# A change to a kernel

A Trainium2 kernel in raw Bass. Each change is traced through the code before it is run; then its result is given, and at the end why.

## The inputs

From the reference program:

~~~python
D_MODEL = 1024
BATCH = 1
SEQ = 512
DEPTH = 1
GRID_W = 64
CTX_LEN = 256
D_CONV = 512
CONV_W = 3
D_RWKV = 512
HEAD_SIZE = 64
N_RWKV_HEADS = D_RWKV // HEAD_SIZE
D_MIX = D_CONV + D_RWKV
D_DECAY_LORA = 64
D_AAA_LORA = 64
D_GATE_LORA = 128
COL_SIZES = (D_CONV, D_CONV, D_CONV, D_RWKV, D_RWKV, D_RWKV, D_GATE_LORA, D_DECAY_LORA, D_DECAY_LORA, D_AAA_LORA, D_AAA_LORA)
COL_SPLITS = (512, 1024, 1536, 2048, 2560, 3072, 3200, 3264, 3328, 3392)
D_IN_PROJ = 3 * D_CONV + 3 * D_RWKV + D_GATE_LORA + 2 * D_DECAY_LORA + 2 * D_AAA_LORA
N_KEYS = 128
N_EXPERTS = N_KEYS * N_KEYS
PEER_HEADS = 8
PEER_TOPK = 16
D_QUERY = 256
D_HALF = D_QUERY // 2
PEER_CHUNK = 128
NORM_EPS = 1e-6
LNX_EPS = 64e-5
kernel_name = 'hybrid_conv_rwkv7_peer_dit_layer'
_drawn_inputs = setup_inputs
def setup_inputs(seed: int = 0) -> dict:
    key = jax.random.key(seed)
    ks = jax.random.split(key, 25)
    L, D = DEPTH, D_MODEL
    def nrm(k, shape, s):
        return jax.random.normal(k, shape, jnp.float32) * s
    return {
        'x': nrm(ks[0], (BATCH, SEQ, D), 1.0),
        'c': nrm(ks[1], (BATCH, D), 1.0),
        'ctx': nrm(ks[2], (BATCH, CTX_LEN, D), 1.0),
        'c_ctx': nrm(ks[3], (D,), 1.0),
        'w_mod': nrm(ks[4], (L, D, 6 * D), 0.5 * D ** -0.5),
        'b_mod': nrm(ks[5], (L, 6 * D), 0.01),
        'norm_gains': 1.0 + nrm(ks[6], (L, 4, D), 0.05),
        'w_in': nrm(ks[7], (L, D, D_IN_PROJ), D ** -0.5),
        'w_out': nrm(ks[8], (L, D_MIX, D), D_MIX ** -0.5),
        'conv_w': nrm(ks[9], (L, CONV_W, D_CONV), CONV_W ** -0.5),
        'tshift_mu': jax.random.uniform(ks[10], (L, 2, 3, D_RWKV), jnp.float32, 0.0, 0.5),
        'decay_w0': jax.random.uniform(ks[11], (L, 2, D_RWKV), jnp.float32, -6.0, 0.0),
        'decay_w2': nrm(ks[12], (L, 2, D_DECAY_LORA, D_RWKV), 0.5 * D_DECAY_LORA ** -0.5),
        'iclr_a0': nrm(ks[13], (L, 2, D_RWKV), 0.5),
        'iclr_a2': nrm(ks[14], (L, 2, D_AAA_LORA, D_RWKV), 0.5 * D_AAA_LORA ** -0.5),
        'gate_w2': nrm(ks[15], (L, D_GATE_LORA, D_RWKV), D_GATE_LORA ** -0.5),
        'k_k': 0.85 + nrm(ks[16], (L, D_RWKV), 0.05),
        'k_a': 1.0 + nrm(ks[17], (L, D_RWKV), 0.05),
        'r_k': nrm(ks[18], (L, N_RWKV_HEADS, HEAD_SIZE), 0.1),
        'lnx_g': 1.0 + nrm(ks[19], (L, D_RWKV), 0.05),
        'lnx_b': nrm(ks[20], (L, D_RWKV), 0.01),
        'peer_wq': nrm(ks[21], (L, D, PEER_HEADS * D_QUERY), D ** -0.5),
        'peer_subkeys': nrm(ks[22], (L, PEER_HEADS, 2, N_KEYS, D_HALF), D_HALF ** -0.5),
        'peer_u': nrm(ks[23], (L, N_EXPERTS, D), D ** -0.5),
        'peer_v': nrm(ks[24], (L, N_EXPERTS, D), D ** -0.5),
    }
def setup_inputs(seed=0):
    import zlib
    import numpy as np
    out = dict(_drawn_inputs(seed))
    spreads = {}
    factors = {'lnx_b': 5.396}
    for name, (base, spread) in spreads.items():
        noise = np.random.default_rng([zlib.crc32(name.encode()), seed]).standard_normal(out[name].shape)
        drawn = base * np.exp(spread * noise) if base else spread * noise
        out[name] = __import__('jax').numpy.asarray(drawn.astype(out[name].dtype))
    for name, factor in factors.items():
        out[name] = (out[name] * factor).astype(out[name].dtype)
    return out
~~~

## The kernel

This version passes the check below. Parts that the changes do not touch are left out, as marked.

~~~python
import concourse.bass as bass
from concourse import mybir
from contextlib import ExitStack
F32 = mybir.dt.float32
U32 = mybir.dt.uint32
ALU = mybir.AluOpType
ACT = mybir.ActivationFunctionType
AX = mybir.AxisListType
P = 128
D = 1024
KT = D // P
T = 512
TC = 256
TT = T + TC
NT = T // P
# ... lines 16 to 18 left out
PAIRS = 4
C = 64
# ... lines 21 to 27 left out
HEADS = 8
# ... lines 29 to 48 left out
def _layer(nc, stack, x, c, ctx_in, c_ctx, w_mod, b_mod, norm_gains, w_in, w_out, conv_w, tshift_mu,
           decay_w0, decay_w2, iclr_a0, iclr_a2, gate_w2, k_k, k_a, r_k, lnx_g, lnx_b,
           peer_wq, peer_subkeys, peer_u, peer_v, out):
    ARENA = 51200
    arena = stack.enter_context(nc.sbuf_tensor("arena", [P, ARENA], F32))
    psum = [stack.enter_context(nc.psum_tensor(f"bank{i}", [P, 512], F32)) for i in range(8)]
    class Cut:
        def __init__(self, at, end=ARENA):
            self.at, self.end = at, end
        def __call__(self, *shape):
            n = 1
            for s in shape:
                n *= s
            a = arena[:, self.at:self.at + n]
            self.at += n
            assert self.at <= self.end, (self.at, self.end)
            if len(shape) == 2:
                a = a.rearrange("p (a b) -> p a b", b=shape[1])
            elif len(shape) == 3:
                a = a.rearrange("p (a b c) -> p a b c", b=shape[1], c=shape[2])
            elif len(shape) == 4:
                a = a.rearrange("p (a b c d) -> p a b c d", b=shape[1], c=shape[2], d=shape[3])
            return a
    def sem(name):
        return stack.enter_context(nc.semaphore(name))
    keep = Cut(0)
    ident = keep(P)
    xn = keep(NT, D)
# ... lines 77 to 83 left out
    silu_col = keep(KT, 2)
    yconv = keep(PAIRS, T)
    bonus = keep(PAIRS, T)
    gate = keep(PAIRS, T)
    pc_all = keep(2 * PAIRS, NCH)
    KEEP_END = keep.at
    cut = Cut(KEEP_END)
# ... lines 91 to 109 left out
    cut = Cut(s3)
# ... lines 111 to 140 left out
    cut = Cut(KEEP_END)
# ... lines 142 to 157 left out
    Yb = cut(NXC, 2, 2, DH)
    cut = Cut(ARENA - 2048)
# ... lines 160 to 170 stand in the diff
    YT = h2T.rearrange("p a b -> p (a b)").rearrange("p (i c) -> p i c", c=P)
# ... lines 172 to 190 stand in the diff
    oh = cut(TOPK, NCAND)
    v16 = cut(2, TOPK)
# ... lines 193 to 207 left out
    acts = cut(2, TOPK)
    gel = cut(2, TOPK)
# ... lines 210 to 220 stand in the diff
    kr_dram = nc.dram_tensor("kr_scratch", [2 * PAIRS, P, NCH * P], F32, kind="Internal").ap()
    vs_dram = nc.dram_tensor("vs_scratch", [PAIRS, P, NCH * P], F32, kind="Internal").ap()
    s_c = sem("cond_loaded")
    s_prow = sem("param_rows_loaded")
    s_x = [sem(f"latents_loaded{i}") for i in range(NT)]
# ... lines 226 to 251 left out
    s_spill = sem("spilled")
# ... lines 253 to 270 left out
    s_rb = [sem(f"state_read_split{d}") for d in range(2)]
    s_y1 = [sem(f"y_from_state{d}") for d in range(2)]
    s_c2 = [sem(f"chunk_applied{d}") for d in range(2)]
    s_tm = [sem(f"state_decayed{d}") for d in range(2)]
    s_st = [sem(f"state_written{d}") for d in range(2)]
    s_y2 = [sem(f"y_from_chunk{d}") for d in range(2)]
# ... lines 277 to 286 stand in the diff
    s_ha = sem("head_norm_scalar")
    s_yt = sem("y_transposed")
    s_yv = sem("y_affine")
    s_yg = sem("y_gated")
    s_op = sem("mixer_output")
    s_n1 = sem("norm1_scalar")
    s_m1 = sem("norm1_vector")
    s_h2 = sem("h2_rows")
# ... lines 295 to 307 stand in the diff
    s_tk = sem("experts_chosen")
    s_ex = sem("probabilities_raised")
# ... lines 310 to 321 left out
    s_pass_sp, s_pass_dve, s_pass_pool = sem("sync_passed"), sem("vector_passed"), sem("pool_passed")
# ... lines 323 to 325 left out
    wmod_v = w_mod[0].rearrange("(p k) n -> p k n", k=KT)
    win_v = w_in[0].rearrange("(k p) n -> p k n", p=P)
    def credit(engine, semaphore, n):
        engine.sem_inc(semaphore, n)
    def apart(engine, passed):
        engine.sem_inc(passed, 1)
    W1, W2 = [psum[0], psum[2]], [psum[1], psum[3]]
    C1, C2 = [psum[4], psum[6]], [psum[5], psum[7]]
# ... lines 334 to 354 left out
    NVC = VC["x", LV - 1]
    NPL = 2
# ... lines 357 to 362 stand in the diff
        do(0, 1, (0, 0), True)
        do(0, 2, (0, 1), True)
        with engine.Fori(1, PAIRS) as p:
# ... lines 366 to 369 left out
    def sync4(sp):
        sp.wait_ge(s_done3, PAIRS + 1)
        def do(p, b, chain, first):
            n = 3 * p + b
            for d in range(2):
# ... lines 375 to 377 left out
                if not first:
                    apart(sp, s_pass_sp)
                    sp.wait_ge(s_c1[d], 12 * (p - 1) + 4 * b + 4)
                    apart(sp, s_pass_sp)
                sp.dma_start(BKs[:, d].rearrange("p a b -> p (a b)"), bk_dram[2 * p + d][:, src]).then_inc(s_bkl[d], 16)
# ... lines 383 to 388 stand in the diff
        def put(i):
            n[0] += 1
            i.then_inc(s_mask, 1)
            pool.wait_ge(s_mask, n[0])
        for d in range(2):
            put(nc.gpsimd.memset(msk_e[:, d], 1.0))
# ... lines 395 to 413 left out
        for d in range(2):
            for l in range(6):
                s = 1 << l
                v = lvl[:, d, l].rearrange("p (n w) -> p n w", w=2 * s)
                put(nc.gpsimd.affine_select(out=v, in_=v, compare_op=ALU.is_ge, fill=0.0, base=s - 1 + d * s,
                                            pattern=[[2 * s, P // (2 * s)], [0, 2 * s]], channel_multiplier=-1))
        return n[0]
    def pool4(pool):
# ... lines 422 to 427 stand in the diff
                pool.wait_ge(s_vc[d], NVC * n + VC["go"])
                nc.gpsimd.tensor_tensor(ZZ[:, d], NBD[:, d], bcast(lvl[:, d, 0], ALL, ALL), ALU.mult).then_inc(s_zt[d], 1)
                pool.wait_ge(s_zt[d], 2 * n + 1)
                nc.gpsimd.tensor_tensor(ZZ[:, d], ZZ[:, d], bcast(ident, ALL, ALL), ALU.add).then_inc(s_pl[d], 1)
# ... lines 432 to 434 left out
                nc.gpsimd.tensor_tensor(XX[:, d], XX[:, d], bcast(ident, ALL, ALL), ALU.add).then_inc(s_pl[d], 1)
        steps4(pool, do, lambda: None)
    def scalar4(act):
        def copies(cp, cb, i, which):
            for d in range(2):
# ... lines 440 to 442 left out
                if which == 0:
                    act.wait_ge(s_rb[d], 12 * cp + 4 * cb + i + 1)
# ... lines 445 to 449 left out
                nc.scalar.activation(Yb[LOW, xc, d, which, :], src[LOW, DH:P], ACT.Identity).then_inc([s_y1, s_y2][which][d], 1)
        def chain_part(chain, i, first):
# ... lines 452 to 454 left out
            if i == 0 and cb == 1 and not first:
# ... lines 456 to 461 stand in the diff
                act.wait_ge(s_mk[d], NMK * n + MK["bkT"])
                nc.scalar.activation(BKT[:, d], v3(W1[d][:, :]), ACT.Identity).then_inc(s_ac[d], 1)
            for d in range(2):
# ... lines 465 to 468 left out
                nc.scalar.activation(v3(SV[:, b, d]), v3(W2[d][:, :]), ACT.Identity).then_inc(s_ac[d], 1)
# ... lines 470 to 478 stand in the diff
                    act.wait_ge(s_c2[d], 12 * (p - 1) + 4 * b + 4)
                nc.scalar.activation(v3(QQ[:, b, d]), v3(W2[d][:, :]), ACT.Identity).then_inc(s_ac[d], 1)
# ... lines 481 to 484 left out
    def vector4(dve):
        def split(cp, cb, i):
            for d in range(2):
                dve.wait_ge(s_c1[d], 12 * cp + 4 * cb + i + 1)
                nc.vector.tensor_tensor(RB[:, d], C1[d][:, 0:P], mix_diag, ALU.mult).then_inc(s_rb[d], 1)
            if (cb, i) == (2, 3):
                return
            for d in range(2):
# ... lines 493 to 496 left out
                nc.vector.scalar_tensor_tensor(TMPS[:, d], v3(SV[:, cb, d])[:, ci], pc_all[:, 2 * cp + d, c:c + 1],
                                               v3(KVP[:, cb, d])[:, ci], ALU.mult, ALU.add).then_inc(s_tm[d], 1)
# ... lines 499 to 515 left out
        def total(cp):
            for d in range(2):
                dve.wait_ge(s_y1[d], 8 * cp + 8)
                dve.wait_ge(s_y2[d], 8 * cp + 8)
            nc.vector.tensor_reduce(ysum[:, cp], Yb.rearrange("p x d s v -> p x v d s"), AX.XY, ALU.add).then_inc(s_ys, 1)
        def do(p, b, chain, first):
# ... lines 522 to 530 left out
            for d in range(2):
# ... lines 532 to 537 left out
                nc.vector.tensor_tensor(v3(LE[:, b, d])[HIGH], g[HIGH], bcast(msk_e[:, d], HIGH, ALL), ALU.mult).then_inc(s_vc[d], 1)
# ... lines 539 to 545 left out
            for l in range(LV):
                for d in range(2):
                    dve.wait_ge(s_mk[d], NMK * n + MK["a", l])
                    nc.vector.tensor_tensor(AA[:, d], v3(W1[d][:, :]), bcast(lvl[:, d, l + 1], ALL, ALL), ALU.mult).then_inc(s_vc[d], 1)
                if chain and l < NB:
                    split(*chain, l)
                for d in range(2):
                    if l < LV - 1:
                        dve.wait_ge(s_mk[d], NMK * n + MK["z", l])
                        nc.vector.tensor_tensor(ZZ[:, d], v3(W2[d][:, :]), ZZ[:, d], ALU.add).then_inc(s_vc[d], 1)
                    dve.wait_ge(s_mk[d], NMK * n + MK["x", l])
                    nc.vector.tensor_tensor(XX[:, d], v3(W1[d][:, :]), XX[:, d], ALU.add).then_inc(s_vc[d], 1)
# ... lines 558 to 567 left out
    def tensor4(pe):
        def read_state(cp, cb, i, first):
            for d in range(2):
# ... lines 571 to 574 left out
                if not (first and yc == 0):
                    pe.wait_ge(s_y1[d], yc)
                if not (first and cb == 0 and i == 0):
                    pe.wait_ge(s_rb[d], 12 * cp + 4 * cb + i)
# ... lines 579 to 581 left out
        def apply_chunk(cp, cb, i, first):
            for d in range(2):
                ci = ITEMS[d][i]
                pe.wait_ge(s_rb[d], 12 * cp + 4 * cb + i + 1)
                if i == 0:
                    pe.wait_ge(s_ac[d], NAC * (3 * cp + cb) + AC["q"])
                yc = 8 * cp + max(4 * (cb - 1) + i, 0)
# ... lines 589 to 594 stand in the diff
            m.then_inc(s, 1)
        def do(p, b, chain, first):
# ... lines 597 to 606 left out
            for d in range(2):
                pe.wait_ge(s_ac[d], NAC * n + AC["vT"])
                four(lambda i: nc.tensor.matmul(W1[d][:, P * i:P * i + P], BKT[:, d, i], v3(SV[:, b, d])[:, i],
                                                start=True, stop=True), s_mk[d])
                pe.wait_ge(s_krl[2 * b + d], 32 * p + 32)
                four(lambda i: nc.tensor.matmul(W2[d][:, P * i:P * i + P], BKs[LOW, d, i], v3(LE[:, b, d])[LOW, i],
                                                start=True, stop=True), s_mk[d])
            for d in range(2):
# ... lines 615 to 624 stand in the diff
                        pe.wait_ge(s_ac[d], NAC * n + AC["m"])
                    else:
                        pe.wait_ge(s_vc[d], NVC * n + VC["x", l - 1])
# ... lines 628 to 633 stand in the diff
                    if l < LV - 1:
# ... lines 635 to 647 left out
                apply_chunk(PAIRS - 1, 2, i, False)
# ... lines 649 to 677 stand in the diff
    def scalar5(act):
        y = ysum.rearrange("p a x v -> p (a x) v")
        act.wait_ge(s_hn, 2)
        nc.scalar.activation(ysq.rearrange("p a x v -> p (a x) v"), y, ACT.Square).then_inc(s_ha, 1)
        act.wait_ge(s_hn, 3)
        nc.scalar.activation(st5[:, 32:64], st5[:, 32:64], ACT.Sqrt, bias=eps[:, 2:3], scale=1.0 / DH).then_inc(s_ha, 1)
        for p in range(PAIRS):
            for b in range(2):
                act.wait_ge(s_yt, 2 * p + b + 1)
                bank = v3(psum[2 * p + b][:, :])
                for rows, cols in ((LOW, slice(DH, P)), (HIGH, slice(0, DH))):
                    o = yrw[rows, p, 256 * b:256 * b + 256].rearrange("p (i c) -> p i c", c=DH)
                    i = nc.scalar.activation(o, bank[rows, :, cols], ACT.Identity, bias=par[rows, p, LNX_B:LNX_B + 1],
                                             scale=par[rows, p, LNX_G:LNX_G + 1])
                i.then_inc(s_yv, 1)
        n = [0]
# ... lines 694 to 699 stand in the diff
                if n[0]:
# ... lines 701 to 723 stand in the diff
            n[0] += 1
            i.then_inc(s_hn, 1)
# ... lines 726 to 732 stand in the diff
        put(nc.vector.tensor_tensor(y, y, st5[:, 0:32].unsqueeze(2).broadcast_to([P, 32, DH]), ALU.subtract))
        dve.wait_ge(s_ha, 1)
        put(nc.vector.tensor_reduce(st5[:, 32:64], ysq.rearrange("p a x v -> p (a x) v"), AX.X, ALU.add))
        dve.wait_ge(s_ha, 2)
        put(nc.vector.reciprocal(st5[:, 32:64], st5[:, 32:64]))
        dve.wait_ge(s_yz, 1)
# ... lines 739 to 807 stand in the diff
            for k in range(KT):
                a = (yconv if k < PAIRS else yrw)[:, k % PAIRS, P * t:P * t + P]
                for h in range(2):
# ... lines 811 to 844 stand in the diff
    def tiles6(engine, body, tail):
        body(0, True)
        with engine.Fori(1, NT) as t:
            body(t, False)
        tail()
    def sync6(sp):
        with sp.Fori(0, NT) as t:
            sp.wait_ge(s_fv, 4 * t + 8)
# ... lines 853 to 859 stand in the diff
            ring, table, sems, used = [(U, peer_u[0], s_u, s_dot), (V, peer_v[0], s_v, s_mm)][kind]
            if not (first and hi == 0 and j < RING):
                pool.wait_ge(used, NSL * g + j + 1 - RING)
            apart(pool, s_pass_pool)
# ... lines 864 to 866 left out
        def body(t, first):
            for h in range(HEADS):
                g = t * HEADS + h
                pool.wait_ge(s_tk, g + 1)
# ... lines 871 to 876 stand in the diff
        def tail():
            for j in range(NSL):
# ... lines 879 to 885 stand in the diff
        def diags(g, hp):
            for j in range(NSL):
                if not (isinstance(g, int) and g == 0 and j < 4):
                    act.wait_ge(s_mm, NSL * g + j - 3)
                nc.scalar.activation(diag[:, j % 4], ident, ACT.Identity, scale=wts[:, hp % 2, j:j + 1]).then_inc(s_dg, 1)
        def exps(g):
# ... lines 892 to 894 left out
            nc.scalar.activation(prob, top, ACT.Exp, bias=ntop[:, 0:1], accum_out=psum_[:, 0:1]).then_inc(s_ex, 1)
        def finish(t):
            act.wait_ge(s_mm, NSL * HEADS * (t + 1))
            act.wait_ge(s_fv, 4 * t + 4)
            nc.scalar.activation(fsq[:, 0:512], PO[0][:, :], ACT.Square, accum_out=fst[:, 0:1]).then_inc(s_fa, 1)
            act.wait_ge(s_fa, 3 * t + 1)
# ... lines 901 to 909 stand in the diff
                if h == 0:
# ... lines 911 to 916 stand in the diff
                act.wait_ge(s_tk, g + 1)
                if h < HEADS - 2:
                    stage_scores(t, h + 2)
                else:
                    stage_scores(t + 1, h + 2 - HEADS)
# ... lines 922 to 932 left out
    def vector6(dve):
        NL = LINKS
        def topk(g, hp, first):
# ... lines 936 to 941 left out
            dve.wait_ge(s_scs, g + 1)
# ... lines 943 to 960 left out
            at = 0
# ... lines 962 to 989 left out
        def finish(t):
            dve.wait_ge(s_fa, 3 * t + 2)
            nc.vector.tensor_tensor(fst[:, 2:3], fst[:, 0:1], fst[:, 1:2], ALU.add).then_inc(s_fv, 1)
# ... lines 993 to 1001 left out
            nc.vector.tensor_tensor(ot, ot, xn[:, t, :], ALU.add).then_inc(s_fv, 1)
# ... lines 1003 to 1027 left out
    def tensor6(pe):
        def experts(g, hp, first):
            for j in range(NSL):
                pe.wait_ge(s_dg, NSL * g + j + 1)
                pe.wait_ge(s_v[j % RING], 32 * g + 16 * (j // RING) + 16)
                for h in range(2):
# ... lines 1034 to 1042 stand in the diff
                    experts(g - 1, h - 1, first)
                elif not first:
                    experts(g - 1, HEADS - 1, False)
        tiles6(pe, body, lambda: experts(NT * HEADS - 1, HEADS - 1, False))
# ... lines 1047 to 1050 left out
    def _(sp):
        sp.dma_start(cc[:, 0, :], c[0].rearrange("(p k) -> p k", k=KT)).then_inc(s_c, 16)
        sp.dma_start(cc[:, 1, :], c_ctx.rearrange("(p k) -> p k", k=KT)).then_inc(s_c, 16)
        sp.dma_start(prow[0:16, :], b_mod[0, 0:2048].rearrange("(r q) -> r q", q=P)).then_inc(s_prow, 16)
        sp.dma_start(prow[16:24, :], norm_gains[0, 0].rearrange("(r q) -> r q", q=P)).then_inc(s_prow, 16)
        rows = [tshift_mu[0, 0, 0], tshift_mu[0, 0, 1], tshift_mu[0, 0, 2],
# ... lines 1057 to 1062 left out
        for i in range(8):
            if i >= 3:
                sp.wait_ge(s_mod, i - 2)
            sp.dma_start([wm, wm2, wm3][i % 3], wmod_v[:, :, 256 * i:256 * i + 256]).then_inc(s_wm[i % 3], 16)
            if i == 0:
                for t in range(NT):
                    sp.dma_start(xn[:, t, :], x_v[t]).then_inc(s_x[t], 16)
# ... lines 1070 to 1074 left out
        def lora_loads(p):
            for d in range(2):
                sp.dma_start(lora[DH * d:DH * d + DH, 0, 0, :],
                             decay_w2[0, d, :, bass.ds(p * P, P)]).then_inc(s_lora, 16)
                sp.dma_start(lora[DH * d:DH * d + DH, 0, 1, :],
                             iclr_a2[0, d, :, bass.ds(p * P, P)]).then_inc(s_lora, 16)
            sp.dma_start(gw, gate_w2[0, :, bass.ds(p * P, P)]).then_inc(s_lora, 16)
        def pair_loads(p, first):
            for j, base in enumerate((16, 12, 20)):
                sp.wait_ge(s_pj, 3 * p + j + 1)
                sp.dma_start(wring[:, j], win_v[:, :, bass.ds(base * P + p * P, P)]).then_inc(s_w[j], 16)
# ... lines 1086 to 1089 left out
        def spills(p):
            sp.wait_ge(s_vs, 2 * p + 2)
            sp.dma_start(vs_dram[p], VSb.rearrange("p a b -> p (a b)")).then_inc(s_spill, 16)
            for d in range(2):
                sp.wait_ge(s_bk, 2 * p + d + 1)
                sp.dma_start(bk_dram[2 * p + d], BKb[:, d].rearrange("p a b -> p (a b)")).then_inc(s_spill, 16)
                sp.dma_start(kr_dram[2 * p + d], KRb[:, d].rearrange("p a b -> p (a b)")).then_inc(s_spill, 16)
# ... lines 1097 to 1104 left out
        with sp.Fori(1, PAIRS) as q:
            for j, base in enumerate((4, 8, 0)):
                sp.wait_ge(s_pj, 3 * (q + PAIRS) + j + 1)
                apart(sp, s_pass_sp)
                sp.dma_start(wring[:, j], win_v[:, :, bass.ds(base * P + q * P, P)]).then_inc(s_w[j], 16)
        sp.wait_ge(s_spill, 16 * 5 * PAIRS)
# ... lines 1111 to 1113 left out
    def _(pool):
        n = [0]
        def put(i, done=s_const):
            n[0] += 1
            i.then_inc(done, 1)
            pool.wait_ge(done, n[0])
# ... lines 1120 to 1125 left out
        put(nc.gpsimd.affine_select(out=ident, in_=ident, compare_op=ALU.not_equal, fill=1.0, base=0,
                                    pattern=[[-1, P]], channel_multiplier=1))
# ... lines 1128 to 1139 left out
    def _(act):
# ... lines 1141 to 1143 left out
        for i in range(NTC + NT):
# ... lines 1145 to 1152 left out
            nc.scalar.activation(sq, src, ACT.Square, accum_out=ssq[:, i:i + 1]).then_inc(s_ssq, 1)
        act.wait_ge(s_ssq, NTC + NT)
        nc.scalar.activation(rstd[:, 0:6], ssq[:, 0:6], ACT.Sqrt, bias=eps[:, 0:1], scale=1.0 / D).then_inc(s_ssq, 1)
# ... lines 1156 to 1172 left out
        nc.scalar.activation(lo_a[:, 0:TC], psum[3][:, 0:TC], ACT.Identity).then_inc(s_pe, 1)
        act.wait_ge(s_pj, 3)
        nc.scalar.activation(lo_g, psum[4][:, 0:T], ACT.Sigmoid).then_inc(s_pe, 1)
        def pair(p, first):
# ... lines 1177 to 1197 left out
            nc.scalar.activation(kraw[:, CO:CO + TC], psum[1][:, 0:TC], ACT.Identity).then_inc(s_pe, 1)
# ... lines 1199 to 1202 left out
            nc.scalar.activation(rraw[:, 1:1 + T], psum[2][:, 0:T], ACT.Identity).then_inc(s_pe, 1)
            act.wait_ge(s_sh, 3 * p + 1)
            nc.scalar.activation(sqk, kS, ACT.Square, scale=pp[:, K_K:K_K + 1]).then_inc(s_kk, 1)
# ... lines 1206 to 1210 left out
            nc.scalar.activation(vraw[:, CO:CO + TC], psum[4][:, 0:TC], ACT.Identity).then_inc(s_pe, 1)
# ... lines 1212 to 1214 left out
            if not first:
                act.wait_ge(s_spill, 16 * 5 * p)
# ... lines 1217 to 1235 left out
    def _(dve):
# ... lines 1237 to 1267 left out
        def pair(p, first):
# ... lines 1269 to 1303 left out
            def products(d):
# ... lines 1305 to 1322 left out
                at = C - 1 if d == 0 else 0
# ... lines 1324 to 1348 left out
        def rows(a):
# ... lines 1350 to 1461 left out
        if a.dtype.kind in "iu":
# ... lines 1463 to 1472 left out
~~~

## The check

Each version is built for the chip and then run in the instruction-level simulator with its race detector on. The run must end, and the outputs must be finite and agree with the reference within bounds. A version can fail by a data race, a semaphore race, a deadlock, NaN or inf, wrong values, a read of memory that it has not written, or a refusal by the build. The simulator fills memory that was never written with NaN and refuses most reads of bytes that still belong to an earlier tile.

## Change 1, to the kernel above

~~~diff
--- before.py
+++ after.py
@@ -160,11 +160,15 @@
     msk_e = cut(2, P)
     msk_o = cut(2, P)
     lvl = cut(2, 6, P)
+    cut = Cut(41984, ARENA - 2048)
+    wmr = cut(KT, 256)
+    silb = cut(KT, P)
+    rows = cut(4, D)
+    g1row, sh2row, a2row, g2row = (rows[:, i, :] for i in range(4))
     cut = Cut(KEEP_END + 8192)
     H2N = cut(NT, D)
     SC = arena[:, KEEP_END:KEEP_END + (NT + 1) * 2048].rearrange("p (t h k) -> p t h k", h=2 * HEADS, k=KEYS)
     brow = arena[:, KEEP_END:KEEP_END + 7 * D]
-    silb = arena[:, KEEP_END + 7 * D:KEEP_END + 8 * D].rearrange("p (k q) -> p k q", q=P)
     ysq = H2N.rearrange("p a b -> p (a b)")[:, 2048:4096].rearrange("p (a x v) -> p a x v", x=NXC, v=DH)
     assert cut.at == KEEP_END + 8192 + 4096
     h2T = cut(KT, T)
@@ -172,19 +176,15 @@
     U = cut(RING, D)
     V = cut(RING, D)
     wo = U
-    wmr = V.rearrange("p a b -> p (a b)").rearrange("p (s k n) -> p s k n", s=2, k=KT)
+    wqA = V.rearrange("p s (k n) -> p s k n", k=KT)
     late = cut.at
-    yrw = cut(PAIRS, T)
-    g1row = cut(D)
-    a2row = cut(D)
-    sh2row = cut(D)
     tmp5 = cut(D)
-    g2row = cut(D)
     st5 = cut(96)
+    yrw = arena[:, ARENA - 2048:].rearrange("p (a b) -> p a b", b=T)
     sh5 = arena[:, KEEP_END:KEEP_END + D]
-    cut = Cut(late, late + 2048 + 4 * D)
-    h2cur = cut(D)
-    ot = cut(D)
+    h2cur = arena[:, ARENA - 2048:ARENA - 1024]
+    ot = arena[:, ARENA - 1024:]
+    cut = Cut(cut.at, 41984 + 3072 + 3 * D)
     diag = cut(4, P)
     SCs = cut(2, 2, KEYS)
     mr = cut(2, KEYS)
@@ -210,11 +210,11 @@
     wts = cut(2, TOPK)
     fst = cut(8)
     fsq = gate.rearrange("p a b -> p (a b)")[:, 0:512]
-    dump_ = gate.rearrange("p a b -> p (a b)")[:, 512:512 + D]
     wq2 = yconv.rearrange("p a b -> p (a b)").rearrange("p (s k n) -> p s k n", s=2, k=KT)
-    skn = bonus.rearrange("p a b -> p (a b)")[:, 0:256].rearrange("p (s n) -> p s n", s=2)
-    skT = bonus.rearrange("p a b -> p (a b)")[:, 256:512].rearrange("p (s n) -> p s n", s=2)
-    qT = bonus.rearrange("p a b -> p (a b)")[:, 512:1536].rearrange("p (s n) -> p s n", s=2)
+    skn = gate.rearrange("p a b -> p (a b)").rearrange("p (s n) -> p s n", n=P)
+    skT = bonus.rearrange("p a b -> p (a b)").rearrange("p (s n) -> p s n", n=P)
+    qT = arena[:, KEEP_END + 2048:KEEP_END + 3072].rearrange("p (s n) -> p s n", n=T)
+    qB = gate.rearrange("p a b -> p (a b)")[:, 1024:1024 + 6 * P].rearrange("p (s n) -> p s n", n=3 * P)
     def v3(a):
         return a.rearrange("p (i c) -> p i c", c=P)
     bk_dram = nc.dram_tensor("bk_scratch", [2 * PAIRS, P, NCH * P], F32, kind="Internal").ap()
@@ -277,10 +277,11 @@
     s_ys = sem("y_summed")
     s_br = sem("rows_loaded")
     s_wo = sem("wout_loaded")
-    s_wr = [sem(f"wmod_row_weights{i}") for i in range(2)]
+    s_wr = sem("wmod_row_weights")
     s_sb = sem("silu_spread")
     s_mr = sem("modulation_rows")
     s_me = sem("modulation_rows_moved")
+    s_row = sem("rows_finished")
     s_yz = sem("y_transpose_zeroed")
     s_m0 = sem("head_sums")
     s_hn = sem("head_norm_vector")
@@ -295,13 +296,18 @@
     s_h2t = sem("h2_transposed")
     s_h2e = sem("h2_columns")
     s_wq = [sem(f"wq_loaded{i}") for i in range(2)]
-    s_sk = [sem(f"subkeys_loaded{i}") for i in range(2)]
+    s_sk = sem("subkeys_loaded")
+    s_wa = [sem(f"wq_half_loaded{i}") for i in range(2)]
     s_skt = sem("subkeys_transposed")
     s_ske = sem("subkeys_moved")
     s_q = sem("queries")
     s_qe = sem("queries_moved")
     s_s = sem("scores")
     s_se = sem("scores_moved")
+    s_qb = sem("late_queries")
+    s_qbe = sem("late_queries_moved")
+    s_sb6 = sem("late_scores")
+    s_sbe = sem("late_scores_moved")
     s_io = sem("iota_made")
     s_scs = sem("scores_staged")
     s_lk = sem("topk_links")
@@ -357,6 +363,7 @@
     def bcast(m, rows, cols):
         w = cols.stop - cols.start
         return m[rows, cols].unsqueeze(1).broadcast_to([rows.stop - rows.start, NB, w])
+    MOD_BLOCKS = [[0], [1], [2, 3]]
     LOW, HIGH, ALL = slice(0, DH), slice(DH, P), slice(0, P)
     def steps4(engine, do, tail):
         do(0, 0, None, True)
@@ -383,6 +390,11 @@
                 sp.dma_start(VSs[:, d].rearrange("p a b -> p (a b)"), vs_dram[p][:, src]).then_inc(s_vsl[d], 16)
                 sp.dma_start(LE[LOW, b, d, :], kr_dram[2 * p + d][LOW, src]).then_inc(s_krl[2 * b + d], 16)
                 sp.dma_start(LO[HIGH, b, d, :], kr_dram[2 * p + d][HIGH, src]).then_inc(s_krl[2 * b + d], 16)
+            for j in MOD_BLOCKS[b]:
+                if not (first and j == 0):
+                    sp.wait_ge(s_mr, 4 * p + j)
+                    apart(sp, s_pass_sp)
+                sp.dma_start(wmr, wmod_v[:, :, bass.ds(p * D + (2 * D + 256 * j), 256)]).then_inc(s_wr, 16)
         steps4(sp, do, lambda: None)
     def pool_masks(pool):
         n = [0]
@@ -422,6 +434,8 @@
         pool.wait_ge(s_done3, PAIRS + 1)
         for d in range(2):
             nc.gpsimd.memset(NBD[:, d], 0.0).then_inc(s_nz, 1)
+        pool.wait_ge(s_spill, 16 * 5 * PAIRS)
+        nc.gpsimd.tensor_copy(silb, silu_col[:, :, 0:1].broadcast_to([P, KT, P])).then_inc(s_sb, 1)
         def do(p, b, chain, first):
             n = 3 * p + b
             for d in range(2):
@@ -456,6 +470,9 @@
                 act.wait_ge(s_ys, cp)
             copies(cp, cb, i, 0)
             copies(cp, cb, i, 1)
+        def mod_row(p, j):
+            act.wait_ge(s_mr, 4 * p + j + 1)
+            nc.scalar.activation(rows[:, p, 256 * j:256 * j + 256], C1[j % 2][:, P:P + 256], ACT.Identity).then_inc(s_me, 1)
         def do(p, b, chain, first):
             n = 3 * p + b
             for d in range(2):
@@ -470,9 +487,12 @@
             for d in range(2):
                 act.wait_ge(s_mk[d], NMK * n + MK["nT"])
                 nc.scalar.activation(MBD[:, d], v3(W2[d][:, :]), ACT.Identity).then_inc(s_ac[d], 1)
+            mod_row(p, b)
             for i in range(NB):
                 if chain:
                     chain_part(chain, i, first)
+                if b == 2 and i == 0:
+                    mod_row(p, 3)
             for d in range(2):
                 act.wait_ge(s_mk[d], NMK * n + MK["q"])
                 if not first:
@@ -589,6 +609,22 @@
                 if not (first and yc == 0):
                     pe.wait_ge(s_y2[d], yc)
                 nc.tensor.matmul(C2[d][:, 0:P], v3(QQ[:, cb, d])[:, ci], RB[:, d], start=True, stop=True).then_inc(s_c2[d], 1)
+        def mod_row(p, j, first):
+            if first and j == 0:
+                pe.wait_ge(s_sb, 1)
+            if not (first and j < 2):
+                pe.wait_ge(s_me, 4 * p + j - 1)
+            d = j % 2
+            read = 4 * (3 * p + min(j, 2) - 1) + (j == 3)
+            copied = [8 * p - 4, 8 * p, 8 * p, 8 * p + 1][j]
+            if not first or read > 0:
+                pe.wait_ge(s_rb[d], read)
+            if not first or copied > 0:
+                pe.wait_ge(s_y1[d], copied)
+            pe.wait_ge(s_wr, 64 * p + 16 * j + 16)
+            for k in range(KT):
+                m = nc.tensor.matmul(C1[j % 2][:, P:P + 256], silb[:, k, :], wmr[:, k, :], start=k == 0, stop=k == KT - 1)
+            m.then_inc(s_mr, 1)
         def four(f, s):
             for i in range(NB):
                 m = f(i)
@@ -615,10 +651,13 @@
                 pe.wait_ge(s_vc[d], NVC * n + VC["kv"])
                 four(lambda i: nc.tensor.matmul(W1[d][:, P * i:P * i + P], BKs[HIGH, d, i], v3(LO[:, b, d])[HIGH, i],
                                                 start=True, stop=True), s_mk[d])
+            mod_row(p, b, first)
             for d in range(2):
                 pe.wait_ge(s_vc[d], NVC * n + VC["go"])
                 four(lambda i: nc.tensor.transpose(W2[d][:, P * i:P * i + P], NBD[:, d, i], ident), s_mk[d])
             for l in range(LV):
+                if b == 2 and l == 1:
+                    mod_row(p, 3, first)
                 for d in range(2):
                     if l == 0:
                         pe.wait_ge(s_pl[d], NPL * n + 2)
@@ -628,6 +667,10 @@
                     four(lambda i: nc.tensor.matmul(W1[d][:, P * i:P * i + P], MBD[:, d, i], ZZ[:, d, i],
                                                     start=True, stop=True), s_mk[d])
                 if chain and l < NB:
+                    if l == 0:
+                        pe.wait_ge(s_me, 4 * p + b + 1)
+                    if b == 2 and l == 1:
+                        pe.wait_ge(s_me, 4 * p + 4)
                     read_state(*chain, l, first)
                 for d in range(2):
                     pe.wait_ge(s_vc[d], NVC * n + VC["a", l])
@@ -649,29 +692,27 @@
         steps4(pe, do, tail)
     wout_v = w_out[0].rearrange("(k p) n -> p k n", p=P)
     wq_v = peer_wq[0].rearrange("(k p) n -> p k n", p=P)
-    skey_v = peer_subkeys[0].rearrange("h s k d -> (h s) k d")
+    skey_v = peer_subkeys[0].rearrange("h s k d -> k (h s) d")
     HS = 2 * HEADS
     def sync5(sp):
         sp.wait_ge(s_ys, PAIRS)
         sp.dma_start(brow[:, 0:4 * D], b_mod[0, 2 * D:6 * D].unsqueeze(0).broadcast_to([P, 4 * D])).then_inc(s_br, 16)
         sp.dma_start(brow[:, 4 * D:7 * D], norm_gains[0, 1:4].rearrange("g d -> (g d)").unsqueeze(0)
                      .broadcast_to([P, 3 * D])).then_inc(s_br, 16)
-        for u in range(8):
-            if u >= 2:
-                sp.wait_ge(s_mr, u - 1)
-            sp.dma_start(wmr[:, u % 2], wmod_v[:, :, 2 * D + 512 * u:2 * D + 512 * u + 512]).then_inc(s_wr[u % 2], 16)
-            if u == 1:
-                sp.dma_start(wo, wout_v).then_inc(s_wo, 16)
+        sp.dma_start(wo, wout_v).then_inc(s_wo, 16)
+        for i in range(8):
+            sp.dma_start(wqA[:, i], wq_v[:, :, P * i:P * i + P]).then_inc(s_wa[i // 4], 16)
+        sp.wait_ge(s_yg, 2 * PAIRS)
+        sp.dma_start(skn, skey_v).then_inc(s_sk, 16)
+        for i in range(8, HS):
+            if i % 4 == 0:
+                sp.wait_ge(s_q, i // 4 - 1)
+            sp.dma_start(wqA[:, i % 8], wq_v[:, :, P * i:P * i + P]).then_inc(s_wa[i // 4 % 2], 16)
         sp.wait_ge(s_op, NT)
-        for a in range(2):
-            sp.dma_start(wq2[:, a], wq_v[:, :, P * a:P * a + P]).then_inc(s_wq[a], 16)
-            sp.dma_start(skn[:, a], skey_v[a]).then_inc(s_sk[a], 16)
-        with sp.Fori(1, HEADS) as h:
-            for a in range(2):
-                sp.wait_ge(s_q, 2 * h - 1 + a)
-                sp.wait_ge(s_skt, 2 * h - 1 + a)
-                sp.dma_start(wq2[:, a], wq_v[:, :, bass.ds(h * (2 * P) + P * a, P)]).then_inc(s_wq[a], 16)
-                sp.dma_start(skn[:, a], skey_v[2 * h + a]).then_inc(s_sk[a], 16)
+        for i in range(HS):
+            if i >= 2:
+                sp.wait_ge(s_qb, i - 1)
+            sp.dma_start(wq2[:, i % 2], wq_v[:, :, P * i:P * i + P]).then_inc(s_wq[i % 2], 16)
     def pool5(pool):
         pool.wait_ge(s_ys, PAIRS)
         nc.gpsimd.memset(YT, 0.0).then_inc(s_yz, 1)
@@ -694,6 +735,11 @@
         def put(i):
             n[0] += 1
             i.then_inc(s_n1, 1)
+        def columns(t):
+            for h in range(2):
+                act.wait_ge(s_h2t, 2 * t + h + 1)
+                nc.scalar.activation(h2T[:, 4 * h:4 * h + 4, P * t:P * t + P], v3(psum[2 * t + h][:, :]),
+                                     ACT.Identity).then_inc(s_h2e, 1)
         for t in range(NT):
             act.wait_ge(s_op, t + 1)
             for h in range(2):
@@ -701,23 +747,30 @@
                     act.wait_ge(s_n1, n[0])
                 put(nc.scalar.activation(tmp5[:, 0:512], psum[2 * t + h][:, :], ACT.Square,
                                          accum_out=st5[:, 64 + 2 * t + h:65 + 2 * t + h]))
-        for t in range(NT):
+            if t >= 1:
+                columns(t - 1)
             act.wait_ge(s_m1, 5 * t + 1)
             put(nc.scalar.activation(st5[:, 80 + t:81 + t], st5[:, 76 + t:77 + t], ACT.Sqrt, bias=eps[:, 0:1], scale=1.0 / D))
             act.wait_ge(s_m1, 5 * t + 4)
-            put(nc.scalar.activation(yrw.rearrange("p a b -> p (a b)")[:, 0:D], xn[:, t, :], ACT.Square,
-                                     accum_out=st5[:, 84 + t:85 + t]))
+            act.wait_ge(s_n1, n[0])
+            put(nc.scalar.activation(tmp5, xn[:, t, :], ACT.Square, accum_out=st5[:, 84 + t:85 + t]))
             act.wait_ge(s_n1, n[0])
             put(nc.scalar.activation(st5[:, 88 + t:89 + t], st5[:, 84 + t:85 + t], ACT.Sqrt, bias=eps[:, 0:1], scale=1.0 / D))
-        for t in range(NT):
-            for h in range(2):
-                act.wait_ge(s_h2t, 2 * t + h + 1)
-                nc.scalar.activation(h2T[:, 4 * h:4 * h + 4, P * t:P * t + P], v3(psum[2 * t + h][:, :]),
-                                     ACT.Identity).then_inc(s_h2e, 1)
-        with act.Fori(0, HEADS) as h:
-            for a in range(2):
-                act.wait_ge(s_q, 2 * h + a + 1)
-                nc.scalar.activation(qT[:, a], psum[a][:, :], ACT.Identity).then_inc(s_qe, 1)
+        act.wait_ge(s_row, 5)
+        for b in range(4):
+            act.wait_ge(s_skt, b + 1)
+            nc.scalar.activation(skT[:, 4 * b:4 * b + 4], v3(psum[b][:, :]), ACT.Identity).then_inc(s_ske, 1)
+        for b in range(4):
+            act.wait_ge(s_q, b + 1)
+            nc.scalar.activation(qT[:, b % 2], psum[4 + b % 2][:, :], ACT.Identity).then_inc(s_qe, 1)
+            act.wait_ge(s_s, b + 1)
+            nc.scalar.activation(SC[:, 0, 4 * b:4 * b + 4], v3(psum[b % 2][:, :]), ACT.Identity).then_inc(s_se, 1)
+            if b == 0:
+                act.wait_ge(s_se, 1)
+                act.wait_ge(s_h2, 2 * NT)
+                for h in range(2):
+                    nc.scalar.activation(SCs[:, h], SC[:, 0, 2 * h:2 * h + 2, :], ACT.Identity).then_inc(s_scs, 1)
+        columns(NT - 1)
     def vector5(dve):
         n = [0]
         def put(i):
@@ -726,7 +779,6 @@
             dve.wait_ge(s_hn, n[0])
         dve.wait_ge(s_ys, PAIRS)
         y = ysum.rearrange("p a x v -> p (a x) v")
-        nc.vector.tensor_copy(silb, silu_col[:, :, 0:1].broadcast_to([P, KT, P])).then_inc(s_sb, 1)
         nc.vector.tensor_reduce(st5[:, 0:32], y, AX.X, ALU.add).then_inc(s_m0, 1)
         dve.wait_ge(s_m0, 1)
         put(nc.vector.tensor_scalar(st5[:, 0:32], st5[:, 0:32], 1.0 / DH, None, ALU.mult))
@@ -739,69 +791,55 @@
         rs = st5[:, 32:64].unsqueeze(2).broadcast_to([P, 32, DH])
         nc.vector.tensor_tensor(YT[HIGH, :, 0:DH], y[HIGH], rs[HIGH], ALU.mult)
         put(nc.vector.tensor_tensor(YT[LOW, :, DH:P], y[LOW], rs[LOW], ALU.mult))
-        dve.wait_ge(s_br, 32)
-        m = [0]
-        for u in range(8):
-            kind, h = u // 2, u % 2
-            row = [g1row, sh2row, a2row, g2row][kind][:, 512 * h:512 * h + 512]
-            dve.wait_ge(s_mr, u + 1)
-            m[0] += 1
-            nc.vector.tensor_tensor(row, psum[u][:, :], brow[:, D * kind + 512 * h:D * kind + 512 * h + 512],
-                                    ALU.add).then_inc(s_me, 1)
-            if kind != 1:
-                dve.wait_ge(s_me, m[0])
-                g = {0: 4, 2: 5, 3: 6}[kind]
-                m[0] += 1
-                nc.vector.scalar_tensor_tensor(row, row, 1.0 if kind == 2 else 0.0,
-                                               brow[:, D * g + 512 * h:D * g + 512 * h + 512], ALU.add, ALU.mult).then_inc(s_me, 1)
         for p in range(PAIRS):
             dve.wait_ge(s_yv, 2 * p + 2)
             nc.vector.tensor_tensor(yrw[:, p], yrw[:, p], bonus[:, p], ALU.add).then_inc(s_yg, 1)
             dve.wait_ge(s_yg, 2 * p + 1)
             nc.vector.tensor_tensor(yrw[:, p], yrw[:, p], gate[:, p], ALU.mult).then_inc(s_yg, 1)
+        dve.wait_ge(s_br, 32)
+        dve.wait_ge(s_me, 16)
+        nc.vector.tensor_tensor(rows.rearrange("p a b -> p (a b)"), rows.rearrange("p a b -> p (a b)"), brow[:, 0:4 * D],
+                                ALU.add).then_inc(s_row, 1)
+        dve.wait_ge(s_row, 1)
+        nc.vector.tensor_tensor(g1row, g1row, brow[:, 4 * D:5 * D], ALU.mult).then_inc(s_row, 1)
+        nc.vector.scalar_tensor_tensor(a2row, a2row, 1.0, brow[:, 5 * D:6 * D], ALU.add, ALU.mult).then_inc(s_row, 1)
+        nc.vector.tensor_tensor(g2row, g2row, brow[:, 6 * D:7 * D], ALU.mult).then_inc(s_row, 2)
+        dve.wait_ge(s_row, 5)
         k = [0]
         def link(i):
             k[0] += 1
             i.then_inc(s_m1, 1)
             dve.wait_ge(s_m1, k[0])
         for t in range(NT):
-            dve.wait_ge(s_n1, 2 * t + 2 if t == 0 else 8 + 3 * t)
-            if t == 0:
-                dve.wait_ge(s_n1, 8)
+            dve.wait_ge(s_n1, 5 * t + 2)
             link(nc.vector.tensor_tensor(st5[:, 76 + t:77 + t], st5[:, 64 + 2 * t:65 + 2 * t], st5[:, 65 + 2 * t:66 + 2 * t], ALU.add))
-            dve.wait_ge(s_n1, 8 + 3 * t + 1)
+            dve.wait_ge(s_n1, 5 * t + 3)
             link(nc.vector.reciprocal(st5[:, 80 + t:81 + t], st5[:, 80 + t:81 + t]))
             for h in range(2):
                 i = nc.vector.scalar_tensor_tensor(sh5[:, 512 * h:512 * h + 512], psum[2 * t + h][:, :],
                                                    st5[:, 80 + t:81 + t], g1row[:, 512 * h:512 * h + 512], ALU.mult, ALU.mult)
             link(i)
             link(nc.vector.tensor_tensor(xn[:, t, :], xn[:, t, :], sh5, ALU.add))
-            dve.wait_ge(s_n1, 8 + 3 * t + 3)
+            dve.wait_ge(s_n1, 5 * t + 5)
             link(nc.vector.reciprocal(st5[:, 88 + t:89 + t], st5[:, 88 + t:89 + t]))
             nc.vector.scalar_tensor_tensor(H2N[:, t, :], xn[:, t, :], st5[:, 88 + t:89 + t], a2row, ALU.mult,
                                            ALU.mult).then_inc(s_h2, 1)
             dve.wait_ge(s_h2, 2 * t + 1)
             nc.vector.tensor_tensor(H2N[:, t, :], H2N[:, t, :], sh2row, ALU.add).then_inc(s_h2, 1)
-        with dve.Fori(0, HEADS) as h:
-            for a in range(2):
-                dve.wait_ge(s_skt, 2 * h + a + 1)
-                nc.vector.tensor_copy(skT[:, a], psum[2 + a][:, 0:P]).then_inc(s_ske, 1)
-            for a in range(2):
-                dve.wait_ge(s_s, 2 * h + a + 1)
-                nc.vector.tensor_copy(SC[:, 0:NT, 2 * h + a, :], v3(psum[4 + a][:, :])).then_inc(s_se, 1)
     def tensor5(pe):
-        pe.wait_ge(s_sb, 1)
-        for u in range(8):
-            pe.wait_ge(s_wr[u % 2], 16 * (u // 2 + 1))
-            for k in range(KT):
-                m = nc.tensor.matmul(psum[u][:, :], silb[:, k, :], wmr[:, u % 2, k, :], start=k == 0, stop=k == KT - 1)
-            m.then_inc(s_mr, 1)
         pe.wait_ge(s_hn, 5)
-        pe.wait_ge(s_me, 14)
+        pe.wait_ge(s_me, 16)
         for b in range(8):
             for i in range(4):
                 m = nc.tensor.transpose(psum[b][:, P * i:P * i + P], YT[:, 4 * b + i, :], ident)
             m.then_inc(s_yt, 1)
+        def columns(t):
+            pe.wait_ge(s_h2, 2 * t + 2)
+            for h in range(2):
+                for k in range(4):
+                    m = nc.tensor.transpose(psum[2 * t + h][:, P * k:P * k + P],
+                                            H2N[:, t, P * (4 * h + k):P * (4 * h + k) + P], ident)
+                m.then_inc(s_h2t, 1)
         pe.wait_ge(s_wo, 16)
         pe.wait_ge(s_yg, 2 * PAIRS)
         for t in range(NT):
@@ -811,34 +849,38 @@
                     m = nc.tensor.matmul(psum[2 * t + h][:, :], a, wo[:, k, 512 * h:512 * h + 512],
                                          start=k == 0, stop=k == KT - 1)
             m.then_inc(s_op, 1)
-        for t in range(NT):
-            pe.wait_ge(s_h2, 2 * t + 2)
-            for h in range(2):
-                for k in range(4):
-                    m = nc.tensor.transpose(psum[2 * t + h][:, P * k:P * k + P],
-                                            H2N[:, t, P * (4 * h + k):P * (4 * h + k) + P], ident)
-                m.then_inc(s_h2t, 1)
-        pe.wait_ge(s_h2e, 2 * NT)
-        for moved in (s_ske, s_qe, s_se):
-            credit(pe, moved, 2)
-        with pe.Fori(0, HEADS) as h:
-            for a in range(2):
-                pe.wait_ge(s_sk[a], 16 * h + 16)
-                pe.wait_ge(s_ske, 2 * h + 2)
-                nc.tensor.transpose(psum[2 + a][:, 0:P], skn[:, a], ident).then_inc(s_skt, 1)
-                pe.wait_ge(s_wq[a], 16 * h + 16)
-                pe.wait_ge(s_qe, 2 * h + 2)
+            if t:
+                columns(t - 1)
+        pe.wait_ge(s_sk, 16)
+        pe.wait_ge(s_h2e, 4)
+        for b in range(4):
+            for i in range(4):
+                m = nc.tensor.transpose(psum[b][:, P * i:P * i + P], skn[:, 4 * b + i], ident)
+            m.then_inc(s_skt, 1)
+        def queries(b):
+            pe.wait_ge(s_wa[b % 2], 64 * (b // 2 + 1))
+            if b >= 2:
+                pe.wait_ge(s_qe, b - 1)
+            else:
+                pe.wait_ge(s_h2e, 6)
+            for i in range(4):
                 for k in range(KT):
-                    m = nc.tensor.matmul(psum[a][:, :], wq2[:, a, k, :], h2T[:, k, :], start=k == 0, stop=k == KT - 1)
-                m.then_inc(s_q, 1)
-            for a in range(2):
-                pe.wait_ge(s_ske, 2 * h + a + 3)
-                pe.wait_ge(s_qe, 2 * h + a + 3)
-                pe.wait_ge(s_se, 2 * h + 2)
-                for t in range(NT):
-                    m = nc.tensor.matmul(psum[4 + a][:, P * t:P * t + P], qT[:, a, P * t:P * t + P], skT[:, a],
-                                         start=True, stop=True)
-                m.then_inc(s_s, 1)
+                    m = nc.tensor.matmul(psum[4 + b % 2][:, P * i:P * i + P], wqA[:, 4 * (b % 2) + i, k, :], h2T[:, k, 0:P],
+                                         start=k == 0, stop=k == KT - 1)
+            m.then_inc(s_q, 1)
+        def scores(b):
+            pe.wait_ge(s_ske, 4)
+            pe.wait_ge(s_qe, b + 1)
+            if b >= 2:
+                pe.wait_ge(s_se, b - 1)
+            for i in range(4):
+                m = nc.tensor.matmul(psum[b % 2][:, P * i:P * i + P], qT[:, b % 2, P * i:P * i + P], skT[:, 4 * b + i],
+                                     start=True, stop=True)
+            m.then_inc(s_s, 1)
+        for b in range(4):
+            queries(b)
+            scores(b)
+        columns(NT - 1)
     PO = [psum[6], psum[7]]
     NSL = TOPK
     out_v = out[0].rearrange("(t p) d -> t p d", p=P)
@@ -853,7 +895,7 @@
             sp.dma_start(out_v[t], ot).then_inc(s_out, 16)
         sp.wait_ge(s_out, 16 * NT + 16)
     def pool6(pool):
-        pool.wait_ge(s_se, HS + 2)
+        pool.wait_ge(s_h2, 2 * NT)
         nc.gpsimd.iota(iot[:, 0:NCAND], pattern=[[1, NCAND]], base=0, channel_multiplier=0,
                        allow_small_or_imprecise_dtypes=True).then_inc(s_io, 1)
         def gather(kind, g, hi, j, first):
@@ -871,6 +913,8 @@
                 for j in range(NSL):
                     gather(0, g, h, j, first)
                     if h:
+                        if first and h == 1 and j == 0:
+                            pool.wait_ge(s_q, 4)
                         gather(1, g - 1, h - 1, j, first)
                     elif not first:
                         gather(1, g - 1, HEADS - 1, j, False)
@@ -879,7 +923,6 @@
                 gather(1, NT * HEADS - 1, HEADS - 1, j, False)
         tiles6(pool, body, tail)
     def scalar6(act):
-        act.wait_ge(s_se, HS + 2)
         def stage_scores(t, h):
             g = t * HEADS + h
             nc.scalar.activation(SCs[:, h % 2], SC[:, t, 2 * h:2 * h + 2, :], ACT.Identity).then_inc(s_scs, 1)
@@ -901,9 +944,14 @@
             nc.scalar.activation(fsq[:, 0:512], PO[1][:, :], ACT.Square, accum_out=fst[:, 1:2]).then_inc(s_fa, 1)
             act.wait_ge(s_fv, 4 * t + 5)
             nc.scalar.activation(fst[:, 3:4], fst[:, 2:3], ACT.Sqrt, bias=eps[:, 0:1], scale=1.0 / D).then_inc(s_fa, 1)
-        stage_scores(0, 0)
-        stage_scores(0, 1)
         exps(0)
+        def late_scores(h):
+            for a in range(2):
+                act.wait_ge(s_qb, 2 * h + a + 1)
+                nc.scalar.activation(qB[:, a], psum[2 + a][:, 0:3 * P], ACT.Identity).then_inc(s_qbe, 1)
+            for a in range(2):
+                act.wait_ge(s_sb6, 2 * h + a + 1)
+                nc.scalar.activation(SC[:, 1:NT, 2 * h + a, :], v3(psum[a][:, 0:3 * P]), ACT.Identity).then_inc(s_sbe, 1)
         def body(t, first):
             for h in range(HEADS):
                 g = t * HEADS + h
@@ -911,6 +959,10 @@
                     if not first:
                         act.wait_ge(s_dot, NSL * g)
                     nc.scalar.activation(h2cur, H2N[:, t, :], ACT.Identity).then_inc(s_hc, 1)
+                if first:
+                    late_scores(h)
+                    if h == HEADS - 2:
+                        act.wait_ge(s_sbe, 4)
                 if h or not first:
                     act.wait_ge(s_wt, g)
                     diags(g - 1, (h - 1) % HEADS)
@@ -1034,9 +1086,32 @@
                     m = nc.tensor.matmul(PO[h][:, :], diag[:, j % 4], V[:, j % RING, 512 * h:512 * h + 512],
                                          start=hp == 0 and j == 0, stop=hp == HEADS - 1 and j == NSL - 1)
                 m.then_inc(s_mm, 1)
+        def late_scores(h):
+            for a in range(2):
+                i = 2 * h + a
+                pe.wait_ge(s_wq[a], 16 * h + 16)
+                if h:
+                    pe.wait_ge(s_qbe, i - 1)
+                for k in range(KT):
+                    m = nc.tensor.matmul(psum[2 + a][:, 0:3 * P], wq2[:, a, k, :], h2T[:, k, P:T], start=k == 0, stop=k == KT - 1)
+                m.then_inc(s_qb, 1)
+            for a in range(2):
+                i = 2 * h + a
+                pe.wait_ge(s_qbe, i + 1)
+                if h:
+                    pe.wait_ge(s_sbe, i - 1)
+                else:
+                    pe.wait_ge(s_se, 4)
+                for t in range(3):
+                    m = nc.tensor.matmul(psum[a][:, P * t:P * t + P], qB[:, a, P * t:P * t + P], skT[:, i],
+                                         start=True, stop=True)
+                m.then_inc(s_sb6, 1)
+        pe.wait_ge(s_h2e, 2 * NT)
         def body(t, first):
             for h in range(HEADS):
                 g = t * HEADS + h
+                if first:
+                    late_scores(h)
                 if h:
                     if h == 1 and not first:
                         pe.wait_ge(s_fv, 4 * t + 4)
~~~

### Trace

1. Hunks in order.
- Layout: `wmr`, `silb`, `rows` at 41984..49152; `wqA` over V; `yrw`, `h2cur`, `ot` in the last 2048 words; small tiles end at 48128.
- `dump_` removed; `skn`/`qB` in `gate`, `skT` in `bonus`, `qT` at KEEP_END+2048.
- Semaphores: `s_wr` and `s_sk` become single; `s_row`, `s_wa`, `s_qb`, `s_qbe`, `s_sb6`, `s_sbe` are new.
- Stage 4: SP loads `wmr`, Pool fills `silb`, PE `mod_row` writes `C1[j % 2]` columns 128..383, ACT copies to `rows`.
- Stage 5: row finishing, per-tile `columns`, scores for tile 0 only, early `SCs`.
- Stage 6: `late_scores` for tiles 1..3 on banks 0..3; Pool waits `s_h2` and `s_q`.

2. Layout sums. 41984+2048+1024+4096 = 49152, equal to ARENA-2048. The masks take 256+256+1536 = 2048, so they fit. `late` = KEEP_END+32768. The old cut ended at late+7264 <= 51200, so late <= 43936 and the new `st5` ends at or below 45056, where `rows` starts. V and `tmp5` may overlap `wmr` and `silb`. They are written after `s_ys` reaches 4, which follows the last chain, and PE issued `mod_row(3, 3)` before that chain. Closed. The small tiles stop at 48128, where `g2row` starts; their total cannot be formed from the printed lines, nor can stage 4's end below 41984.

3. First fill of `wmr`, `silb`. SP has waited for `s_spill` and `s_done3`; Pool waits for both before `silb`. Reload j waits `s_mr, 4 * p + j`, so j-1 has been read. `s_wr` after (p=0,j=0) is 16, after (1,2) is 112 = 64+32+16, after (3,3) is 256. One load is in flight at a time. PE waits `s_sb` before its first use.

4. Can `mod_row` meet a reader of C1? The Trainium skill's PSUM page makes two engines in one bank and quadrant a collision, whatever the columns. Readers are Vector `split` (`s_rb`) and ACT copies (`s_y1`). At p=0: j=0 needs nothing, j=1 nothing, j=2 waits rb 4, j=3 waits rb 5 and y1 1. Chain (0,0) gives rb 1..4 and no y1; chunk 0 of (0,1) gives rb 5, y1 1. At p=1: j=0 waits rb 8, y1 4; chains (0,0),(0,1) give exactly these. j=1 waits 12 and 8. At p=3, j=3: rb 4*10+1 = 41, y1 25, both the count after one chunk of (3,1). Closed.

5. The other direction: `read_state` over ACT's read of the row block. At l=0 PE waits `s_me, 4 * p + b + 1`; at b=2, l=1 it waits 4p+4. Block j itself waits 4p+j-1, the copy of j-2 in the same bank. The block's groups are complete before any other `start=True` in the bank. Closed.

6. Do these waits form a cycle? PE issues `mod_row(p,b)` before the `nT` transposes, and ACT takes it after copying `nT`, before chain work. For j=3, PE needs y1 8p+1 from ACT's `chain_part(chain, 0)`, which precedes ACT's `mod_row(p, 3)`. `read_state` of chunk 1 would have needed yc = 8p+1 anyway. ACT's second copy needs `apply_chunk` 0, whose call at l=0 is in left-out lines; no printed line puts it after l=1's wait. SP's j=3 load waits mr 4p+3, given by PE with all inputs of that block already issued. No cycle found.

7. Rows. `s_me` reaches 16; Vector waits 16 and `s_br` 32. The addition covers g1, sh2, a2, g2 in b_mod order; gains at 4D, 5D, 6D match the old g = 4, 5, 6. `s_row` reaches 1+1+1+2 = 5 and Vector waits 5. An increment of 2 on a compute instruction is unusual; the skill overview says compute semaphores go by 1, yet the kernel shows no check refusing it. It remains a small build risk.

8. Norm counts. ACT makes five `s_n1` increments per tile: t=0 waits 2,3,5; t=3 waits 17,18,20. `s_m1` has five links per tile, and ACT waits 5t+1 and 5t+4. PE runs mixer t and then `columns(t-1)`, needing h2 = 2t, which Vector gives without anything later from PE. ACT does `columns(t-1)` before tile t's square root. Bank 2(t-1)+h is overwritten after `s_h2`, past both readers. `tmp5` reuse waits `n[0]`. No wait points forward.

9. Tile-0 scores. `skn` loads after yg 8; transposes to banks 0..3 wait h2e 4. Queries b=0,1 on banks 4,5 wait h2e 6; b=2,3 wait qe 1,2. `wqA` slots 0..3 reload after `s_q` 1, slots 4..7 after 2; waits are 64,64,128,128 on the two `s_wa`. Scores wait ske 4, so banks 0,1 are free, then se 1,2. `qT` lies over `brow`, and ACT waits `s_row` 5; `SC[:, 0]` lies over `sh5`, last read before m1 19. `SCs` may lie over g1row: ACT waits `s_h2` 8. Pool's iota waits the same. V gathers wait `s_q` 4, after all `wqA` reads.

10. Late scores. `wq2` over `yconv` loads after op 4, and load i>=2 waits qb i-1. Bank 2+a: i=2 waits qbe 1, i=15 waits 14. Bank a: se 4 first, then sbe i-1. `qB[a]` is rewritten after qb i+1, behind the earlier PE read. `SC` slot 1 covers `qT`, whose last reader precedes on PE. Experts use banks 6,7 after h2e 8.

11. Is `SC` read on ACT before its own write lands? For h=6 and 7, `stage_scores(1, 0)` and `(1, 1)` need sbe 4, waited at h=6. For later heads, `late_scores(7)` gets sb6 16, which PE issued after sbe 14. Planes 14 and 15 are read at t=1, h=5. ACT meanwhile staged `(1, 1)` after them, Vector waits on that `s_scs` and ACT waits `s_tk`; the skill's ACT queue is strict FIFO, as `YT`'s two writes with one increment also rely on. Ordered.

12. Does stage 6 stall? PE at h does `late_scores(h)`, then experts h-1; ACT does `late_scores(h)`, then diagonals h-1. `h2cur` is written before `late_scores(0)`, so dots run. SP's last load needs qb 14, inside tile 0, while `sync6` wants only later events. `dump_` has no printed use.

13. Weighing: the riskiest new access is the row block in a live C1 bank, closed by the `s_rb`/`s_y1` waits and `s_me` before `read_state`. Residual risk lies in the unseen space totals, the increment of 2 and unseen users of reused buffers. A pass is the forecast.

Verdict before the run: it passes the check (chance of passing: 82 in 100).

### Result

The version passed the check.

## Why change 1 passed

A near version failed with a data race:

~~~text
PsumBankConflict: PSUM bank conflict (core 0): PE WRITE(bank6) and the earlier Activation READ(bank6) both use PSUM bank 6, partitions 0-31, and nothing orders them: the earlier instruction is Activation instruction #181 and engine PE is only synchronized with Activation instructions through #180.
Prior Instruction I-4032 : ACT Activation wait:S[modulation_rows]>=2 out=[dt.float32@arena_set+45312:[[51200, 128], [1, 256]]] in=[dt.float32@bank6_set+128:[[512, 128], [1, 256]], 0, 1, 0] func=ActivationFunctionType.Identity  update:S[modulation_rows_moved]++1
[cut]
~~~

From that version to this one:

~~~diff
--- before.py
+++ after.py
@@ -615,4 +615,11 @@
             if not (first and j < 2):
                 pe.wait_ge(s_me, 4 * p + j - 1)
+            d = j % 2
+            read = 4 * (3 * p + min(j, 2) - 1) + (j == 3)
+            copied = [8 * p - 4, 8 * p, 8 * p, 8 * p + 1][j]
+            if not first or read > 0:
+                pe.wait_ge(s_rb[d], read)
+            if not first or copied > 0:
+                pe.wait_ge(s_y1[d], copied)
             pe.wait_ge(s_wr, 64 * p + 16 * j + 16)
             for k in range(KT):
@@ -650,4 +657,6 @@
                 four(lambda i: nc.tensor.transpose(W2[d][:, P * i:P * i + P], NBD[:, d, i], ident), s_mk[d])
             for l in range(LV):
+                if b == 2 and l == 1:
+                    mod_row(p, 3, first)
                 for d in range(2):
                     if l == 0:
@@ -658,7 +667,9 @@
                     four(lambda i: nc.tensor.matmul(W1[d][:, P * i:P * i + P], MBD[:, d, i], ZZ[:, d, i],
                                                     start=True, stop=True), s_mk[d])
-                if b == 2 and l == 1:
-                    mod_row(p, 3, first)
                 if chain and l < NB:
+                    if l == 0:
+                        pe.wait_ge(s_me, 4 * p + b + 1)
+                    if b == 2 and l == 1:
+                        pe.wait_ge(s_me, 4 * p + 4)
                     read_state(*chain, l, first)
                 for d in range(2):
~~~

The weakest place is the modulation rows built in a live C1 bank. `mod_row` writes `C1[j % 2][:, P:P + 256]`, ACT copies it out, and the next `read_state` writes columns 0 to 127 of the same bank.

The message gives the rule: an ACT read and a PE write of one bank and quadrant need an order. The PSUM page agrees, since disjoint columns still collide.

In the passing version `pe.wait_ge(s_me, 4 * p + b + 1)` at l == 0 supplies it; `pe.wait_ge(s_me, 4 * p + 4)` does so for block 3.

The near version lacks both. Its message names an ACT read of `bank6_set+128` waiting for `modulation_rows` >= 2 and writing arena 45312 = 45056+256: block p=0, j=1, in `C1[1]`. PE knew ACT only through #180, and the read is #181. The PE write is not printed; likely it is `read_state` of chain (0, 0), d=1, issued during do(0, 1). There the added wait is s_me >= 2, exactly that copy. Block 3's own write already waits for s_me >= 2.

In the passing version the opposite direction, a row block against earlier C1 readers, is held by the `s_rb` and `s_y1` waits in `mod_row`.

On a chip. No chip run of this version is shown, and a pass in the simulator leaves that open.

The trace in hindsight. The forecast was right. Step 5 decided it, with step 4 closing the opposite direction; the recounts 5 and 1, 8 and 4, 12 and 8, 41 and 25 hold. Step 11 is false in one support: it ties ACT order to "`YT`'s two writes with one increment", but those writes are `nc.vector.tensor_tensor` on Vector, so they show nothing about ACT. Step 6 rested on the left-out `apply_chunk` call, and step 2 left the small-tile and stage 4 sums unformed. The pass settles, for build and simulator, the doubts over space, the cycle and the `s_row` increment of 2.

To carry over. When a new matmul result borrows free columns of a PSUM bank already in a pipeline, check both directions per bank: the new write after every earlier reader, and the next old write after the new result's copy-out.
